# A change to a kernel

A Trainium2 kernel in raw Bass. Each change is traced through the code before it is run; then its result is given, and at the end why.

## The inputs

From the reference program:

~~~python
D_MODEL = 2048
BATCH = 1
SEQ = 256
DEPTH = 1
HEAD_DIM = 64
Q_BLOCK = 128
A_GROUPS = ((128, 1), (512, 4), (2048, 16))
A_HEADS_PER_GROUP = 4
A_HEADS = A_HEADS_PER_GROUP * len(A_GROUPS)
B_HEADS = 8
B_KV_HEADS = 2
B_WINDOW = 128
C_HEADS = 12
C_KV_HEADS = 2
CMP_BLOCK = 32
CMP_STRIDE = 16
CMP_HIDDEN = 256
SLC_BLOCK = 64
SLC_TOPK = 16
C_WINDOW = 512
N_BRANCHES = 3
D_FF = 5632
RMS_EPS = 1e-6
NEG_INF = -1e30
A_OUT = A_HEADS_PER_GROUP * HEAD_DIM
B_OUT = B_HEADS * HEAD_DIM
C_OUT = C_HEADS * HEAD_DIM
A_QKV_COLS = 3 * A_HEADS * HEAD_DIM
B_Q_COLS = B_HEADS * HEAD_DIM
B_KV_COLS = 2 * B_KV_HEADS * HEAD_DIM
C_Q_COLS = C_HEADS * HEAD_DIM
C_KV_COLS = 6 * C_KV_HEADS * HEAD_DIM
C_GATE_COLS = 3 * C_HEADS
GATE_COLS = N_BRANCHES * D_MODEL
IN_COLS = A_QKV_COLS + B_Q_COLS + B_KV_COLS + C_Q_COLS + C_KV_COLS + C_GATE_COLS + GATE_COLS
DEPTH_2 = 2
GRID_W = 64
D_MIX = D_MODEL
N_MIXERS = 4
D_GROUP = D_MIX // N_MIXERS
N_NA_HEADS = D_GROUP // HEAD_DIM
def setup_inputs(seed=0):
    out = dict(first_inputs(seed))
    for name, value in second_inputs(seed + 1).items():
        if name != "x":
            out[name + "_2"] = value
    return out
def setup_inputs(seed=0):
    import zlib
    import numpy as np
    out = dict(_drawn_inputs(seed))
    spreads = {}
    factors = {'qk_gain': 3.149,
     'sinks': 8.0,
     'cmp_pos': 8.0,
     'ffn2_norm': 2.83,
     'norm_g_2': 8.0,
     'b_ada_2': 7.006,
     'na_rel_bias_2': 8.0,
     'conv_b_2': 8.0,
     'conv_ln_g_2': 8.0,
     'conv_ln_b_2': 8.0,
     'final_g_2': 5.523}
    for name, (base, spread) in spreads.items():
        noise = np.random.default_rng([zlib.crc32(name.encode()), seed]).standard_normal(out[name].shape)
        drawn = base * np.exp(spread * noise) if base else spread * noise
        out[name] = __import__('jax').numpy.asarray(drawn.astype(out[name].dtype))
    for name, factor in factors.items():
        out[name] = (out[name] * factor).astype(out[name].dtype)
    return out
~~~

## The kernel

This version passes the check below. Parts that the changes do not touch are left out, as marked.

~~~python
from contextlib import ExitStack
from math import prod
import numpy as np
import concourse.bass as bass
from concourse import mybir
F32 = mybir.dt.float32
F32R = mybir.dt.float32r
ALU = mybir.AluOpType
ACT = mybir.ActivationFunctionType
AXX = mybir.AxisListType.X
P = 128
S = 256
TT = S // P
D = 2048
DC = D // P
FF = 5632
FC = FF // P
DH = 64
EPS = 1e-6
W2 = 2 * P
KC = 4
SLAB = KC * W2
RING = 4
SPLIT_FFN, SPLIT_MIX = 4, 3
WN, WK = 512, 2
DOWN = FC // WK
NCMP, CMP_STRIDE, CMP_END = 15, 16, 31
# ... lines 28 to 32 left out
FFN_SLABS, FFN_GROUPS = GU_SLABS + DOWN * DOWN_GROUPS, GU_GROUPS + DOWN_GROUPS
# ... lines 34 to 39 left out
S_F1, S_MIX = 0, FFN_SLABS
# ... lines 41 to 50 left out
    for first, groups, ups in ((G_F1, FFN_GROUPS, GU_GROUPS), (G_MIX, MIX_GROUPS, 0), (G_F2, FFN_GROUPS, GU_GROUPS),
                               (G_LAY[0], LAY_GROUPS, 0), (G_LAY[1], LAY_GROUPS, 0)):
# ... lines 53 to 119 left out
    half = DH // 2
# ... lines 121 to 152 left out
AT = 2 * SLAB
SILU = AT + 2 * FC * S
# ... lines 155 to 176 left out
NB = CY + 4 * S
LSQ = NB + 48 * DH
# ... lines 179 to 190 left out
FINAL_PARTS = ((0, 0, 1024), (0, 1024, 2048), (1, 0, 512), (1, 512, 1024), (1, 1024, 1536), (1, 1536, 2048))
# ... lines 192 to 209 left out
    def mark(self, *key):
        key = key[0] if len(key) == 1 else key
        self.n += 1
        self.marks[key] = self.n
        return self.handle, 1
    def after(self, *key):
        key = key[0] if len(key) == 1 else key
        return self.handle, self.marks[key] if self.final else 1
def build(nc, a, out, const, marks, final):
    ctx = ExitStack()
    with ctx:
# ... lines 221 to 224 left out
        def sem(name):
            return ctx.enter_context(nc.semaphore(name))
# ... lines 227 to 230 left out
        hx = sbr("h_split", [P, 2, DC, S])
# ... lines 232 to 277 left out
        ps = ctx.enter_context(nc.psum_tensor("ps", [P, 8, 512], F32))
        def u(start, *shape):
            v = U[0:shape[0], start:start + prod(shape[1:])]
            if len(shape) == 3:
                v = v.rearrange("p (a b) -> p a b", a=shape[1])
            if len(shape) == 4:
                v = v.rearrange("p (a b c) -> p a b c", a=shape[1], b=shape[2])
            return v
# ... lines 286 to 291 left out
        def pcol(name, j=0, n=1):
            return par[:, PCOL[name] + j:PCOL[name] + j + n]
# ... lines 294 to 307 left out
        def raw_part(l, i, m):
            if (l, i, m) == (0, 0, DC - 1):
# ... lines 310 to 317 left out
        def raw_source(l, b, c):
            if by_tensor(l, b):
                return raw_bank(l, b, c // 2)[:, c % 2, :]
            return raw_block(l, b)[:, c, :]
        def shifted(b):
            return u(LSQ + 1024 * (b % 2), P, 4, S)
        ident_in, const_in, gain_in, par_in, mix_in, late_in, small_in, final_in, out_done = (sem(n) for n in (
# ... lines 325 to 330 stand in the diff
        evacuated = sem("evacuated")
        silu_done = sem("silu_done")
        hi_done, lo_pool, lo_vec = sem("hi_done"), sem("lo_pool"), sem("lo_vec")
        act_hi, act_lo = sem("act_hi"), sem("act_lo")
        act_turned = sem("act_turned")
        ada_step, ada_load, ada_red = sem("ada_step"), sem("ada_load"), sem("ada_red")
        ada_split_done, ada_picked = sem("ada_split_done"), sem("ada_picked")
        block_turned = signal("block_turned")
        token_half, x_half, gained, h_rounded = (signal(n) for n in ("token_half", "x_half", "h_gained", "h_rounded"))
        h_ready, turned, squared, mean_done, root_done, rstd_ready, scaled, rounded = (signal(n) for n in (
            "h_ready", "x_turned", "squared", "mean_done", "root_done", "rstd_ready", "scaled", "rounded"))
# ... lines 342 to 354 left out
        def stage_view(n, chunks, cols):
            return stage[:, n % RING, 0:chunks * cols].rearrange("p (c w) -> p c w", c=chunks)
        def quarters(w, col, split=True, k0=0, k1=DC // KC):
# ... lines 358 to 437 left out
        nth, nth_pool, nth_vec, slot, before, _user, _k = {}, {}, {}, {}, {}, {}, 0
# ... lines 439 to 463 left out
        def slab_split(n):
            return (lo_vec, nth_vec[n]) if n in by_vector else (lo_pool, nth_pool[n])
        def released(n):
            return (slab_done, n + 1) if n in plain else slab_split(n)
        def slab_part(n, which, width=SLAB):
            return (ws if in_wide_ring(n) else narrow_ws)[:, slot[n], which, 0:width]
# ... lines 470 to 475 left out
        def gate_acc(f):
            return 1 - PAIR[(G_F1, G_F2)[f]]
        def turn_bank(r, b, half):
            return ps[:, (6 if r in (1, 2) or b % 2 == (r > 2) else 4) + half, :].rearrange("p (c s) -> p c s", c=2)
# ... lines 480 to 485 left out
        def turned_x(r, b, c):
            return h_plain[:, 1, 4 * b + c, :] if by_blocks(r, b) else turn_bank(r, b, c // 2)[:, c % 2, :]
# ... lines 488 to 587 left out
        def _(sp):
            def load(n):
                if n >= RING:
                    sp.wait_ge(*released(n - RING))
                for dst, src in slabs[n]:
                    sp.dma_start(dst, src).then_inc(slab_in[n % RING], 16)
            def load_ada(f, m):
                at = ADA_LOADS * f + m
                w = a["w_ada_2"][f].rearrange("(c p) n -> p c n", p=P)
                if at >= 2:
                    sp.wait_ge(ada_load, at - 1)
                b, k = m // 8, m % 8
                sp.dma_start(u(ADA_RING, P, 2, WK, WN)[:, m % 2], w[:, k * WK:(k + 1) * WK, b * WN:(b + 1) * WN]
                             ).then_inc(ada_in[m % 2], 16)
            def load_ffn(f, s0):
                for i in range(FFN_SLABS):
# ... lines 604 to 607 left out
                    if f == 0 and i == RING + 5:
                        load_small()
                    if f == 1 and i == ADA_AT[0]:
                        sp.wait_ge(evacuated, G_F2 - OUTG)
                    for m in range(ADA_LOADS):
                        if ADA_AT[m] == i:
# ... lines 614 to 620 stand in the diff
                    sp.dma_start(dst, src).then_inc(par_in, 16)
            def load_small():
                sp.dma_start(sinks[:, :], a["sinks"][0:1, :].partition_broadcast(P)).then_inc(small_in, 16)
                for l in range(2):
                    sp.dma_start(logit[:, l, :], a["ret_logit_fwd_2"][l:l + 1, :].partition_broadcast(P)).then_inc(small_in, 16)
                    sp.dma_start(logit[:, 2 + l, :], a["ret_logit_bwd_2"][l:l + 1, :].partition_broadcast(P)).then_inc(small_in, 16)
            def load_partners(l, q):
                half, c = DH // 2, 8 + 2 * (q - 10)
                sp.wait_ge(evacuated, G_LAY[l] + q + 1)
                for p in range(0, P, half):
                    other = p + half if p % DH < half else p - half
                    sp.dma_start(partners[q][p:p + half], lq[other:other + half, c:c + 2, :]).then_inc(partner_in, 16)
            load_ffn(0, S_F1)
# ... lines 634 to 636 left out
            for l in range(2):
                for n in range(S_LAY[l], S_LAY[l] + LAY_SLABS):
                    load(n)
                    k = n - S_LAY[l] - 6
                    if k == 0:
                        sp.wait_ge(*(h_ready.after("cat", 0, 2) if l else rstd_ready.after(3)))
                    if 0 <= k < 32:
                        for p in range(2 * k, 2 * k + 2):
                            sp.dma_start(bias_runs[p:p + 1], bias_row(l, p)).then_inc(bias_sp, 16)
# ... lines 646 to 648 left out
                    if l == 1 and n == S_LAY[l] + 4 * PIECE + 16:
                        sp.wait_ge(*h_ready.after("cat", 1, 2))
                        sp.dma_start(u(FINAL_B, P, D), a["final_g_2"].unsqueeze(0).partition_broadcast(P)).then_inc(final_in, 16)
            def store(k, done):
                T, lo, hi = FINAL_PARTS[k]
                sp.wait_ge(*done)
                sp.dma_start(out[0, T * P:(T + 1) * P, lo:hi], u(RES, P, TT, D)[:, T, lo:hi]).then_inc(out_done, 16)
# ... lines 656 to 659 left out
            sp.wait_ge(out_done, 16 * len(FINAL_PARTS))
        @block.gpsimd
        def _(pool):
            def rest(n):
                pool.wait_ge(hi_done, nth[n])
                nc.gpsimd.tensor_tensor(slab_part(n, 1, size(n)), stage[:, n % RING, 0:size(n)],
                                        slab_part(n, 0, size(n)).bitcast(F32), ALU.subtract).then_inc(lo_pool, 1)
            for n in range(S_END):
                if n == S_MIX + 8:
                    pool.wait_ge(slab_done, S_MIX)
# ... lines 670 to 673 left out
                if n == S_LAY[0] + MASKED:
                    pool.wait_ge(slab_done, S_LAY[0])
# ... lines 676 to 680 left out
                for l in range(2):
                    if n == S_LAY[l] + MASKED:
                        pool.wait_ge(*turned.after(3 + l, 3))
                        if l == 1:
                            pool.wait_ge(*h_ready.after("cat", 0, 2))
# ... lines 686 to 694 left out
        def _(pe):
            mm = nc.tensor.matmul
            def transpose(dst, src):
                n = src.shape[0]
                return nc.tensor.transpose(dst, src, ident[0:n, 0:n])
            def split_passes(bank, n, moving, first, last, chunks=KC, width=W2, col0=0, outs=2):
# ... lines 701 to 709 left out
                for c in range(outs):
                    for kk in range(chunks):
                        at = col0 + c * P
                        ins = mm(bank[:, c * S:(c + 1) * S], w[1][:, kk, at:at + P], moving(kk, 0),
# ... lines 714 to 727 left out
            def raw_product(l, q):
                r, g, n = 3 + l, G_LAY[l] + q, S_LAY[l] + 4 * q
                pe.wait_ge(evacuated, g - 1)
                for k in range(4):
                    if q == 0:
                        pe.wait_ge(*h_ready.after("raw", l, k))
                    w = [slab_part(n + k, i).rearrange("p (c w) -> p c w", c=KC) for i in range(2)]
                    pe.wait_ge(hi_done, nth[n + k])
# ... lines 736 to 740 left out
                    pe.wait_ge(*slab_split(n + k))
# ... lines 742 to 745 left out
                    last.then_inc(slab_done, 1)
                    if q == 0 and k == 0:
# ... lines 748 to 750 left out
                        turn_raw(l, 3, 1).then_inc(*turned.mark("raw", l, 3))
                    if q == 1:
                        turn_scaled(r, k)
                if q == 0:
                    pe.wait_ge(*vec_out.after("rdiag", l))
                    mm(ps[:, 5, 0:S], ones, u(LNX, P, S), start=True, stop=True).then_inc(*pe_out.mark("scales", l))
# ... lines 757 to 761 left out
            def first_product(g, n, r):
                def passes(k, which, i, first=False, last=False):
                    w = slab_part(n + k, which).rearrange("p (c w) -> p c w", c=KC)
                    for c in range(2):
                        for kk in range(KC):
                            ins = mm(acc(g)[:, c * S:(c + 1) * S], w[:, kk, c * P:(c + 1) * P], hx[:, i, KC * k + kk, :],
                                     start=first and c == 0 and kk == 0, stop=last and c == 1 and kk == KC - 1)
                    return ins
                def high(k):
                    pe.wait_ge(hi_done, nth[n + k])
                    pe.wait_ge(*rounded.after(r, k, 1))
                    passes(k, 0, 0, first=k == 0)
                    pe.wait_ge(*slab_split(n + k))
                    passes(k, 1, 0)
                def low(k):
                    pe.wait_ge(*h_ready.after(r, k))
                    passes(k, 0, 1, last=k == 3).then_inc(slab_done, 1)
# ... lines 779 to 784 left out
            def wide_passes(pair, n, stationary, first, last):
                w = [slab_part(n, i).rearrange("p (c w) -> p c w", c=WK) for i in range(2)]
                pe.wait_ge(hi_done, nth[n])
                for kk in range(WK):
                    for T in range(TT):
                        for i in range(2):
                            mm(ps[:, 2 * pair + T, :], stationary(kk, i)[:, T * P:(T + 1) * P], w[0][:, kk, :],
                               start=first and kk == 0 and i == 0, stop=False)
                pe.wait_ge(*slab_split(n))
                for kk in range(WK):
                    for T in range(TT):
# ... lines 796 to 801 stand in the diff
                for T in range(TT):
                    for kk in range(WK):
                        for i in range(2):
                            mm(ps[:, 2 * pair + T, :], stationary(kk, i)[:, T * P:(T + 1) * P], w[0][:, kk, :], start=False, stop=False)
                    if T == 0:
                        pe.wait_ge(*slab_split(n))
                    for kk in range(WK):
                        ins = mm(ps[:, 2 * pair + T, :], stationary(kk, 0)[:, T * P:(T + 1) * P], w[1][:, kk, :],
                                 start=False, stop=kk == WK - 1)
                    ins.then_inc(*(token_half.mark(r) if T == 0 else (slab_done, 1)))
            def tail_passes(pair, n, stationary, r):
                for T in range(TT):
                    for k in range(TAIL):
                        w = [slab_part(n + k, i).rearrange("p (c w) -> p c w", c=WK) for i in range(2)]
                        if T == 0:
                            pe.wait_ge(hi_done, nth[n + k])
                        for kk in range(WK):
                            for i in range(2):
                                mm(ps[:, 2 * pair + T, :], stationary(k, kk, i)[:, T * P:(T + 1) * P], w[0][:, kk, :], start=False, stop=False)
                        if T == 0:
                            pe.wait_ge(*slab_split(n + k))
                        for kk in range(WK):
                            ins = mm(ps[:, 2 * pair + T, :], stationary(k, kk, 0)[:, T * P:(T + 1) * P], w[1][:, kk, :],
                                     start=False, stop=k == TAIL - 1 and kk == WK - 1)
                        if T == 1:
                            ins.then_inc(slab_done, 1)
                        elif k == TAIL - 1:
                            ins.then_inc(*token_half.mark(r))
            def turn_x(r, b):
                if r > 0 and b > 0:
                    pe.wait_ge(*h_ready.after(r, b - 1))
                if r == 0 and b > 1:
                    pe.wait_ge(*h_ready.after(r, b - 2))
# ... lines 835 to 839 left out
                turn(r, b, x, 1).then_inc(*turned.mark(r, b))
            def turn(r, b, src, T):
                for c in range(4):
                    at = b * WN + c * P
                    last = transpose(turn_bank(r, b, c // 2)[:, c % 2, T * P:(T + 1) * P], src[:, T, at:at + P])
                return last
            def turn_scaled(r, b):
# ... lines 847 to 850 left out
                for T in range(TT):
                    pe.wait_ge(*scaled.after(r, b, T))
                    last = turn(r, b, y, T)
                last.then_inc(*turned.mark(r, b))
            def ada_reduce(f, b):
# ... lines 856 to 860 left out
                for i in range(2):
                    last = mm(ps[:, 4, :], ones_r[:, :], ada_split[:, i, :], start=i == 0, stop=i == 1)
                last.then_inc(ada_red, 1)
            def ffn(f, s0, g0, r):
# ... lines 865 to 867 left out
                            ada_reduce(f, b)
                for j in range(GU_GROUPS):
                    for side in range(2):
                        if side == 0 and j > 0:
                            pe.wait_ge(silu_done, GU_GROUPS * f + j)
                        elif g0 + j > 0:
# ... lines 874 to 884 stand in the diff
                                turn_x(2, 3)
                            between(n - s0)
                s1, g1 = s0 + GU_SLABS, g0 + GU_GROUPS
                for d in range(DOWN_GROUPS):
                    if d == 0:
                        pe.wait_ge(silu_done, GU_GROUPS * (f + 1))
# ... lines 891 to 893 left out
                    for q in range(DOWN):
# ... lines 895 to 897 left out
                        act_ = lambda kk, i, q=q: ats[:, i, (WK * q + kk) * S:(WK * q + kk + 1) * S]
# ... lines 899 to 906 left out
            def turn_late_params():
                pe.wait_ge(const_in, 16)
                pe.wait_ge(par_in, 16 * N_PAR)
                for t in range(1, len(PARAM_TILES)):
                    turn_params(t)
            pe.wait_ge(ident_in, 16)
# ... lines 913 to 922 stand in the diff
                    n = NORMED[p][1]
                    pe.wait_ge(*vec_out.after("psq_low", p))
                    if p > 1:
                        pe.wait_ge(*act_out.after("pln", max(q for q in NORMED if q < p)))
                    mm(ps[:, 5, 0:n * S], blocks_r[:, :], squares_split[:, p % 2, 0, 0:n * S], start=True, stop=False)
                    mm(ps[:, 5, 0:n * S], blocks_r[:, :], squares_split[:, p % 2, 1, 0:n * S], start=False, stop=True
# ... lines 929 to 941 left out
            def compression(p):
                if CMP_P0 <= p < CMP_P0 + CMP_STEPS:
# ... lines 944 to 946 left out
                    for q in range(2):
                        n = proj_at(p) + 4 + q
                        pe.wait_ge(*slab_loaded(n))
                        for kk in range(KC):
                            c = KC * (2 * half + q) + kk
                            last = mm(ps[hidden_rows(c % 2), 4, kv * W2:(kv + 1) * W2], u(CBLK + kv * 480, P, DC, 30)[:, c, :],
                                      stage_view(n, KC, W2)[:, kk, :], start=c < 2, stop=c >= DC - 2)
                        last.then_inc(slab_done, 1)
# ... lines 955 to 975 left out
                if p == CMP_P0 + CMP_STEPS + 3:
                    pe.wait_ge(*act_out.after("kcsq"))
                    mm(ps[:, 4, 0:NCMP], blocks, kcs[:, 0, :], start=True, stop=True).then_inc(*pe_out.mark("kcstat"))
            first_product(G_MIX, S_MIX, 1)
            pe.wait_ge(*vec_out.after("rdiag"))
            mm(ps[:, 5, 0:S], ones, u(LN, P, S), start=True, stop=True).then_inc(*pe_out.mark("rstd_b"))
# ... lines 982 to 1124 left out
            for l in range(2):
# ... lines 1126 to 1191 left out
                def square_product(k, moving):
# ... lines 1193 to 1198 left out
                    last.then_inc(slab_done, 1)
# ... lines 1200 to 1207 left out
                for p, q0, q1 in OUT_ORDER:
                    if q0 == 0:
                        pe.wait_ge(evacuated, g + p - 1)
                    for q in range(q0, q1):
                        if p == 0 and q in (0, 4, 6):
                            pe.wait_ge(*h_ready.after("cat", l, {0: 0, 4: 1, 6: 2}[q]))
# ... lines 1214 to 1222 left out
                        if l == 0 and (p, q) == (OUTG - 1, 3):
                            pe.wait_ge(evacuated, X_READY[4] - 1)
                            turn_raw(1, 2, 0)
                            turn_raw(1, 2, 1).then_inc(*turned.mark("raw", 1, 2))
# ... lines 1227 to 1235 left out
        def _(act):
            fn = nc.scalar.activation
            def chained(ins, *key):
                ins.then_inc(*act_out.mark(*key))
                act.wait_ge(*act_out.after(*key))
            act.dma_start(base[:, 0:P], const[:, 0:P]).then_inc(ident_in, 16)
            for b in range(4):
                cols = slice(b * WN, (b + 1) * WN)
                act.dma_start(x[:, 1, cols], a["x"][0, P:2 * P, cols]).then_inc(x_in[b], 16)
                if b == 0:
                    act.dma_start(rowbuf[0:16, 0, :], by_rows(a["ffn1_norm"][0])).then_inc(gain_in, 16)
# ... lines 1247 to 1249 left out
            def rounded_part(n):
                return fn(slab_part(n, 0, size(n)), stage[:, n % RING, 0:size(n)], ACT.Copy)
            def round_upto(n):
                while cursor[0] <= min(n, len(slabs) - 1):
                    m = cursor[0]
                    if m not in plain:
                        act.wait_ge(*slab_loaded(m))
                        if before[m] is not None:
                            act.wait_ge(slab_done, before[m] + 1)
                        rounded_part(m).then_inc(hi_done, 1)
                    cursor[0] += 1
            square_n = [0]
            def squares(r, b, tokens=range(TT)):
                if b == 3 and 0 in tokens:
                    nc.scalar.preload_act_table_set("sqrt_and_others")
                for T in tokens:
                    if r > 0 and b == 3 and T == 0:
                        act.wait_ge(*x_half.after(r))
                    elif r > 0:
# ... lines 1269 to 1275 stand in the diff
            def rstd_of(r):
                act.wait_ge(*mean_done.after(r))
                fn(root[:, r % 2, :], meansq[:, r % 2, :], ACT.Sqrt, bias=eps, scale=1.0 / D).then_inc(*root_done.mark(r))
            def round_h(r, b, gain):
                act.wait_ge(*(block_turned if by_blocks(r, b) else turned).after(r, b))
                for c in range(4):
                    m = 4 * b + c
                    last = fn(hx[:, 0, m, :], turned_x(r, b, c), ACT.Identity, scale=gain[:, m:m + 1])
                    if c % 2:
                        last.then_inc(*rounded.mark(r, b, c // 2))
            def round_raw(l, b):
                act.wait_ge(*(turned.after("raw", l, b) if by_tensor(l, b) else block_turned.after(3 + l, b)))
                for c in range(4):
                    m = 4 * b + c
                    last = fn(raw_part(l, 0, m)[:, 0:S], raw_source(l, b, c), ACT.Identity, scale=ascale[:, l, m:m + 1])
                    if c % 2:
                        last.then_inc(*rounded.mark("raw", l, b, c // 2))
            def gain_h(r, b, gain, shift):
                act.wait_ge(*turned.after(r, b))
                if b > 1:
                    act.wait_ge(*h_ready.after(r, b - 2))
                for c in range(4):
                    m = 4 * b + c
                    last = fn(shifted(b)[:, c, :], turn_bank(r, b, c // 2)[:, c % 2, :], ACT.Identity, scale=gain[:, m:m + 1],
# ... lines 1300 to 1302 left out
            def silu(f, j, s0, r):
                act.wait_ge(slab_done, s0 + 16 * j + 8)
# ... lines 1305 to 1307 left out
                for T in range(TT):
                    last = fn(u(SILU, P, TT, WN)[:, T, :], ps[:, 2 * gate_acc(f) + T, :], ACT.Silu, scale=rstd[:, r, T:T + 1])
# ... lines 1310 to 1314 left out
            def late_params():
                act.wait_ge(small_in, SMALL)
                fn(lgt[:, 0, :], logit[:, :, :].rearrange("p a b -> p (a b)"), ACT.Abs).then_inc(*act_out.mark("labs"))
                act.wait_ge(*act_out.after("labs"))
                fn(lgt[:, 1, :], lgt[:, 0, :], ACT.Exp, scale=-1.0).then_inc(*act_out.mark("lexp"))
                act.wait_ge(*vec_out.after("par", 2))
                fn(cact[:, :], pcol("c_2", 0, DC), ACT.Silu).then_inc(*act_out.mark("cact"))
            def ffn_act(f, s0, g0, r):
                for j in range(GU_GROUPS):
                    for q in range(16):
# ... lines 1325 to 1334 stand in the diff
                            rstd_of(2)
                        if (f, j, q) == (0, 0, 8):
                            act.wait_ge(const_in, 16)
                            fn(ones_r[:, :], ones, ACT.Copy).then_inc(*act_out.mark("ones"))
                            fn(blocks_r[:, :], blocks, ACT.Copy).then_inc(*act_out.mark("blocks"))
                            rstd_of(0)
                        if q == 11:
# ... lines 1342 to 1344 left out
                for i in range(DOWN * DOWN_GROUPS):
                    round_upto(s0 + GU_SLABS + i)
                    if i == 10:
                        round_act(f, GU_GROUPS - 1)
                    if i >= DOWN and i % DOWN == 6:
                        squares(r + 1, i // DOWN - 1)
                    if i >= DOWN and i % DOWN == 10:
                        if f == 0:
# ... lines 1353 to 1364 stand in the diff
            rstd_of(1)
            round_h(1, 3, pcol("mix_norm", 0, DC))
            for p in range(PROJ + 1):
                round_upto(proj_at(p + 1) + 2)
                if p < PROJ and p in NORMED:
                    c0, n, _ = NORMED[p]
                    act.wait_ge(evacuated, G_MIX + p + 1)
# ... lines 1372 to 1378 left out
                round_upto(proj_at(p + 1) + 3)
                if q in NORMED:
# ... lines 1381 to 1383 left out
                    if q == 10:
                        act.wait_ge(*pe_out.after("kcstat"))
                        fn(kcs[:, 1, :], ps[:, 4, 0:NCMP], ACT.Ln, bias=eps, scale=1.0 / DH).then_inc(*act_out.mark("kcln"))
                    chained(fn(u(LN + (q % 2) * 512, P, n * S), ps[:, 5, 0:n * S], ACT.Ln, bias=eps, scale=1.0 / DH), "pln", q)
                    if back:
                        act.wait_ge(*vec_out.after("qk", back[-1]))
                    fn(u(RS + (q % 2) * 512, P, n * S), u(LN + (q % 2) * 512, P, n * S), ACT.Exp, scale=-0.5).then_inc(*act_out.mark("prs", q))
                    if q == 10:
                        fn(kcs[:, 2, :], kcs[:, 1, :], ACT.Exp, scale=-0.5).then_inc(*act_out.mark("kcrs"))
# ... lines 1393 to 1400 left out
                if p == CMP_P0 + CMP_STEPS:
                    act.wait_ge(slab_done, proj_at(p))
# ... lines 1403 to 1471 left out
            for l in range(2):
# ... lines 1473 to 1481 left out
                for p in range(PIECE + 1):
# ... lines 1483 to 1490 left out
                    if 10 <= p < 18:
                        hh, e = p - 10, p % 2
                        act.wait_ge(*biased.after("na", l, hh))
                        for i in range(TT):
                            cols = na_e[:, e, i * S:(i + 1) * S]
# ... lines 1496 to 1541 left out
                for c in range(2):
                    act.wait_ge(*act_out.after("rln", l, c))
                    fn(u(LT1 + 512 * c, P, 512), u(LT1 + 512 * c, P, 512), ACT.Exp, scale=-0.5).then_inc(*act_out.mark("rrs", l, c))
# ... lines 1545 to 1551 left out
                for i in range(8 * OUTG):
                    round_upto(n + min(i + 4, 8 * OUTG - 1))
                    for p in range(OUTG):
                        if i == GATE_AT[p]:
                            act.wait_ge(*pe_out.after("gate_b", l, p))
                            fn(u(GATE_B, P, D)[:, p * WN:(p + 1) * WN], ps[:, 6 + p % 2, :], ACT.Copy).then_inc(*act_out.mark("gate_b", l, p))
# ... lines 1558 to 1562 left out
            for T, k in ((0, 1), (1, 5)):
                squares(5, 3, (T,))
                act.wait_ge(*mean_done.after(5, T))
                fn(root[:, 1, T:T + 1], meansq[:, 1, T:T + 1], ACT.Sqrt, bias=eps, scale=1.0 / D).then_inc(*root_done.mark(5, T))
                act.wait_ge(*rstd_ready.after(5, T))
                act.wait_ge(*vec_out.after("final", 3, T))
                cols = slice(*FINAL_PARTS[k][1:])
# ... lines 1570 to 1575 left out
        def _(dve):
            v = nc.vector
            def chained(ins, *key):
                ins.then_inc(*vec_out.mark(*key))
# ... lines 1580 to 1586 left out
                chained(v.tensor_scalar(half, meansq[:, r % 2, :], -0.5 / D, -0.5 * EPS, ALU.mult, ALU.add), "half", r)
# ... lines 1588 to 1597 left out
                chained(v.tensor_scalar(half, mean_T, -0.5 / D, -0.5 * EPS, ALU.mult, ALU.add), "half", 5, T)
# ... lines 1599 to 1604 left out
                    if t == T and k not in (1, 5):
                        part = u(RES, P, TT, D)[:, T, lo:hi]
                        v.tensor_scalar(part, part, rstd[:, 5, T:T + 1], None, ALU.mult).then_inc(*vec_out.mark("res", k))
            def rest_h(r, b, gain):
                for half in range(2):
                    dve.wait_ge(*rounded.after(r, b, half))
                    m = 4 * b + 2 * half
# ... lines 1612 to 1617 stand in the diff
                src = x[tokens, :, cols].rearrange("p t (c w) -> p t c w", c=4)
                dst = (raw_block(r - 3, b) if r >= 3 else h_plain[:, 1, 4 * b:4 * b + 4, :]).rearrange("p c (t s) -> p t c s", t=TT)
                if a == 0 and 0 in ks:
                    dve.wait_ge(evacuated, X_READY[r] - 3 + b)
                for k in ks:
                    part = slice(k * SQUARE, (k + 1) * SQUARE)
# ... lines 1624 to 1626 left out
            def shift_columns(l, ranges):
                for m0, m1 in ranges:
                    n = m1 - m0
                    if (l, m0) == (0, DC - 1):
# ... lines 1631 to 1638 left out
            def rest_raw(l, b):
                for half in range(2):
                    dve.wait_ge(*rounded.after("raw", l, b, half))
# ... lines 1642 to 1645 left out
                last.then_inc(*h_ready.mark("raw", l, b))
            def split_h(r, b):
                dve.wait_ge(slab_done, S_LAY[r - 3] + 4 * RAW_GROUPS - 4 + b + 1)
                for half in range(2):
                    m = 4 * b + 2 * half
                    dve.wait_ge(*gained.after(r, b, half))
                    v.tensor_copy(hx[:, 0, m:m + 2, :], shifted(b)[:, 2 * half:2 * half + 2, :]).then_inc(*h_rounded.mark(r, b, half))
                dve.wait_ge(*h_rounded.after(r, b, 1))
                v.tensor_tensor(hx[:, 1, 4 * b:4 * b + 4, :], shifted(b), hx[:, 0, 4 * b:4 * b + 4, :].bitcast(F32), ALU.subtract
                                ).then_inc(*h_ready.mark(r, b))
            def scale_x(r, b):
                for T in range(TT):
                    cols = slice(b * WN, (b + 1) * WN)
                    v.tensor_scalar(y[:, T, cols], x[:, T, cols], rstd[:, r, T:T + 1], None, ALU.mult).then_inc(*scaled.mark(r, b, T))
# ... lines 1660 to 1692 left out
            def ada(f, m):
# ... lines 1694 to 1698 left out
                if k == 0:
                    ins = v.tensor_scalar(total, w[:, 0, :], cact[:, 0:1], None, ALU.mult)
                else:
                    dve.wait_ge(ada_load, ADA_LOADS * f + m)
                    ins = v.scalar_tensor_tensor(total, w[:, 0, :], cact[:, 2 * k:2 * k + 1], total, ALU.mult, ALU.add)
# ... lines 1704 to 1923 left out
            def normalise(un):
                E, T, k = un["E"], un["T"], len(un["softmax"])
                dve.wait_ge(*expd.after(un["key"]))
                if un["kind"] == "c":
                    cols = of_heads(un, 2 * (T + 1) * P, NCMP)
# ... lines 1929 to 2033 left out
            for l in range(2):
# ... lines 2035 to 2039 left out
                def raw_evacuate(q):
# ... lines 2041 to 2046 left out
                    for c in range(2):
                        v.tensor_scalar(shift_out[:, c:c + 1], raw_out(l, q, c)[:, S:S + 1], 0.5, None, ALU.mult)
                        ins = v.tensor_tensor(parts[c], raw_out(l, q, c)[:, 0:S], rstd_b[:, :], ALU.mult)
                    ins.then_inc(evacuated, 1)
                    dve.wait_ge(evacuated, g0 + q + 1)
                    for c in range(2):
                        ins = v.tensor_scalar(parts[c], parts[c], 0.5, shift_out[:, c:c + 1], ALU.mult, ALU.add)
# ... lines 2054 to 2063 left out
                def taps(first_tap, last_tap):
                    for at in range(first_tap, min(last_tap, 4 * TAPS)):
# ... lines 2066 to 2068 left out
                        if k == 0:
                            ins = v.tensor_scalar(cy[:, c, :], src, col, pcol("conv_b_2", 4 * l + c), ALU.mult, ALU.add)
                        else:
                            dve.wait_ge(*vec_out.after("tap", l, c, k - 1))
                            ins = v.scalar_tensor_tensor(cy[:, c, :], src, col, cy[:, c, :], ALU.mult, ALU.add)
# ... lines 2074 to 2082 left out
                def evacuate(q):
# ... lines 2084 to 2086 left out
                    if q in (2, 3):
# ... lines 2088 to 2091 left out
                        ins = v.scalar_tensor_tensor(mid, u(LT2, P, 2, S), 1.0, mid, ALU.add, ALU.mult)
                    elif q in (4, 5):
                        ins = v.tensor_scalar(lq[:, c2:c2 + 2, :], k2, DH ** -0.5, None, ALU.mult)
                    elif q in (6, 7):
                        ins = v.tensor_copy(lq[:, 4 + c2:6 + c2, :], k2)
                    elif q in (8, 9, 14, 15):
                        ins = v.tensor_copy(u(LT1 + 512 * (q % 2), P, 512), bank)
                    elif q in (10, 11):
                        ins = v.tensor_scalar(lq[:, 8 + c2:10 + c2, :], k2, DH ** -0.5, None, ALU.mult)
                    elif q in (12, 13):
                        ins = v.tensor_copy(lq[:, 12 + c2:14 + c2, :], k2)
                    elif q in (16, 17):
                        ins = v.tensor_copy(fx[:, c2:c2 + 2, :], k2)
                    else:
                        dve.wait_ge(*act_out.after("lexp", l, q))
                        ins = v.scalar_tensor_tensor(lgate[:, 2 * (q - 18):2 * (q - 18) + 2, :], u(LT2, P, 2, S), 1.0, k2, ALU.add, ALU.mult)
# ... lines 2108 to 2128 left out
                def na_normalised(hh):
# ... lines 2130 to 2132 left out
                    for i in range(TT):
                        cols = na_e[:, e, i * S:(i + 1) * S]
# ... lines 2135 to 2139 left out
                def rotate(q):
                    c = 8 + 2 * (q - 10)
                    pair = lq[:, c:c + 2, :]
# ... lines 2143 to 2149 left out
                def diagonal(p):
# ... lines 2151 to 2155 left out
                    for k in range(2):
                        cols = gate_split[:, k, 4 * p:4 * p + 4].bitcast(F32).unsqueeze(2).broadcast_to([P, 4, P])
# ... lines 2158 to 2273 left out
                def residual(p):
                    dve.wait_ge(*act_out.after("gate_b", l, p))
                    cols = slice(p * WN, (p + 1) * WN)
# ... lines 2277 to 2335 left out
~~~

## The check

Each version is built for the chip and then run in the instruction-level simulator with its race detector on. The run must end, and the outputs must be finite and agree with the reference within bounds. A version can fail by a data race, a semaphore race, a deadlock, NaN or inf, wrong values, a read of memory that it has not written, or a refusal by the build. The simulator fills memory that was never written with NaN and refuses most reads of bytes that still belong to an earlier tile.

## Change 1, to the kernel above

~~~diff
--- before.py
+++ after.py
@@ -325,6 +325,7 @@
             "ident_in", "const_in", "gain_in", "par_in", "mix_in", "late_in", "small_in", "final_in", "out_done"))
         bias_sp, bias_pool, partner_in = sem("bias_sp"), sem("bias_pool"), sem("partner_in")
         x_in = [sem(f"x_in{b}") for b in range(4)]
+        x_first = sem("x_first")
         slab_in = [sem(f"slab_in{k}") for k in range(RING)]
         ada_in = [sem(f"ada_in{k}") for k in range(2)]
         slab_done = sem("slab_done")
@@ -614,7 +615,7 @@
                             load_ada(f, m)
             for b in range(4):
                 cols = slice(b * WN, (b + 1) * WN)
-                sp.dma_start(x[:, 0, cols], a["x"][0, 0:P, cols]).then_inc(x_in[b], 16)
+                sp.dma_start(x[:, 0, cols], a["x"][0, 0:P, cols]).then_inc(x_in[b] if b else x_first, 16)
                 load(b)
             def load_params(k0, k1):
                 for dst, src in PAR_LOADS[k0:k1]:
@@ -796,6 +797,22 @@
                         ins = mm(ps[:, 2 * pair + T, :], stationary(kk, 0)[:, T * P:(T + 1) * P], w[1][:, kk, :],
                                  start=False, stop=last and kk == WK - 1)
                 ins.then_inc(slab_done, 1)
+            def opening_passes(pair, n):
+                w = [slab_part(n, i).rearrange("p (c w) -> p c w", c=WK) for i in range(2)]
+                def sweep(i, k, first=False):
+                    for kk in range(WK):
+                        for T in range(TT):
+                            ins = mm(ps[:, 2 * pair + T, :], hx[:, k, kk, T * P:(T + 1) * P], w[i][:, kk, :],
+                                     start=first and kk == 0, stop=False)
+                    return ins
+                pe.wait_ge(hi_done, nth[n])
+                pe.wait_ge(*rounded.after(0, 0, 0))
+                sweep(0, 0, True)
+                turn_first(1)
+                pe.wait_ge(*h_ready.after(0, 0, "first"))
+                sweep(0, 1)
+                pe.wait_ge(*slab_split(n))
+                sweep(1, 0).then_inc(slab_done, 1)
             def last_passes(pair, n, stationary, r):
                 w = [slab_part(n, i).rearrange("p (c w) -> p c w", c=WK) for i in range(2)]
                 pe.wait_ge(hi_done, nth[n])
@@ -874,11 +891,14 @@
                             pe.wait_ge(evacuated, g0 + j if side else g0 - 1)
                         for q in range(8):
                             n = s0 + 16 * j + 8 * side + q
-                            if j == 0 and side == 0 and q % 2 == 0:
+                            if (f, j, side, q) == (0, 0, 0, 0):
+                                opening_passes(gate_acc(f), n)
+                                continue
+                            if j == 0 and side == 0 and (q % 2 == 0 or (f, q) == (0, 1)):
                                 pe.wait_ge(*h_ready.after(r, q // 2))
                             wide_passes(PAIR[g0] if side else gate_acc(f), n, lambda kk, i, q=q: hx[:, i, WK * q + kk, :], q == 0, q == 7)
-                            if (f, j, side) == (0, 0, 0) and q in (0, 1):
-                                turn_first(2 + q)
+                            if (f, j, side) == (0, 0, 0) and q in (1, 2):
+                                turn_first(1 + q)
                             if (f, j, side, q) == (0, 0, 1, 5):
                                 turn_late_params()
                             if (f, j, side, q) == (1, 0, 0, 1):
@@ -913,10 +933,15 @@
             def turn_first(b):
                 pe.wait_ge(x_in[b], 32)
                 turn_x(0, b)
-            turn_first(0)
+            pe.wait_ge(x_first, 16)
+            turn(0, 0, x, 0)
+            pe.wait_ge(x_in[0], 16)
+            for c in range(4):
+                last = transpose(turn_bank(0, 0, c // 2)[:, c % 2, P:S], x[:, 1, c * P:(c + 1) * P])
+                if c % 2:
+                    last.then_inc(*turned.mark(0, 0, c // 2))
             pe.wait_ge(gain_in, 16)
             turn_params(0)
-            turn_first(1)
             ffn(0, S_F1, G_F1, 0)
             def proj_lag(p):
                 if p in NORMED:
@@ -1269,7 +1294,7 @@
                         act.wait_ge(evacuated, X_READY[r] - 3 + b)
                     if square_n[0]:
                         act.wait_ge(*squared.after(square_n[0] - 1))
-                    dump = u(LSQ, P, WN) if r == 4 and b < 3 else ps[:, 7 if r in (1, 3) and b < 3 else 5, :]
+                    dump = u(SILU, P, WN) if r == 0 else u(LSQ, P, WN) if r == 4 and b < 3 else ps[:, 7 if r in (1, 3) and b < 3 else 5, :]
                     fn(dump, x[:, T, b * WN:(b + 1) * WN], ACT.Square, accum_out=ssq[:, r % 2, T, b:b + 1]
                        ).then_inc(*squared.mark(square_n[0]))
                     square_n[0] += 1
@@ -1325,10 +1350,8 @@
                         round_upto(s0 + 16 * j + q)
                         if j > 0 and q == 10:
                             round_act(f, j - 1)
-                        if (f, j) == (0, 0) and q in (4, 5):
-                            act.wait_ge(*h_ready.after(0, 3))
-                            squares(0, 2 * (q - 4))
-                            squares(0, 2 * (q - 4) + 1)
+                        if (f, j) == (0, 0) and q in (5, 6):
+                            squares(0, q - 3)
                         if (f, j, q) == (1, 0, 5):
                             squares(2, 3)
                         if (f, j, q) == (1, 0, 7):
@@ -1353,12 +1376,23 @@
                             round_h(1, i // DOWN - 1, pcol("mix_norm", 0, DC))
                         else:
                             round_raw(0, i // DOWN - 1)
+            round_upto(S_F1)
             act.wait_ge(*vec_out.after("par", 0))
-            for b in range(4):
-                if b > 1:
-                    round_upto(S_F1 + b)
-                round_h(0, b, pcol("ffn1_norm", 0, DC))
-                round_upto(S_F1 + b)
+            for c in range(4):
+                if c % 2 == 0:
+                    act.wait_ge(*turned.after(0, 0, c // 2))
+                last = fn(hx[:, 0, c, :], turned_x(0, 0, c), ACT.Identity, scale=pcol("ffn1_norm", c))
+                if c % 2:
+                    last.then_inc(*rounded.mark(0, 0, c // 2))
+            squares(0, 0)
+            round_upto(S_F1 + 1)
+            round_h(0, 1, pcol("ffn1_norm", 0, DC))
+            round_upto(S_F1 + 2)
+            squares(0, 1)
+            round_upto(S_F1 + 3)
+            round_h(0, 2, pcol("ffn1_norm", 0, DC))
+            round_upto(S_F1 + 4)
+            round_h(0, 3, pcol("ffn1_norm", 0, DC))
             ffn_act(0, S_F1, G_F1, 0)
             round_upto(S_MIX + 2)
             squares(1, 3)
@@ -1612,6 +1646,8 @@
                     for c in range(2):
                         last = v.scalar_tensor_tensor(hx[:, 1, m + c, :], turned_x(r, b, 2 * half + c), gain[:, m + c:m + c + 1],
                                                       hx[:, 0, m + c, :].bitcast(F32), ALU.mult, ALU.subtract)
+                    if (r, b, half) == (0, 0, 0):
+                        last.then_inc(*h_ready.mark(0, 0, "first"))
                 last.then_inc(*h_ready.mark(r, b))
             def turn_block(r, b, a, ks=range(P // SQUARE)):
                 tokens, cols = slice(a * SQUARE, (a + 1) * SQUARE), slice(b * WN, (b + 1) * WN)
~~~

### Trace

1. The hunks in order.
   - A new semaphore `x_first`.
   - SP's load of `x[:, 0, 0:512]` now increments `x_first` instead of `x_in[0]`.
   - New `opening_passes` for slab 0, on the two gate banks, with `turn_first(1)` inside it.
   - `ffn`: slab 0 of f=0 takes `opening_passes` and `continue`. q=1 gains a wait, and `turn_first(2)` and `turn_first(3)` move to q=1 and q=2.
   - PE prologue: block 0 is turned by token half, with marks `turned (0,0,0)` and `(0,0,1)`.
   - The `squares` dump for r=0 moves from PSUM bank 5 to `u(SILU, P, WN)`.
   - `ffn_act`: squares 2 and 3 go to q=5 and q=6, and the wait on `h_ready(0,3)` goes.
   - The ACT prologue is reordered.
   - `rest_h` gains the mark `h_ready (0,0,"first")`.

2. Semaphore values for x. ACT still posts 16 on `x_in[0]` through `x[:, 1, cols]`, and SP posts 16 on `x_first`. PE waits `x_first` 16 before `turn(0, 0, x, 0)`, then `x_in[0]` 16 before it reads `x[:, 1, ...]`. Could a wait for 32 on `x_in[0]` remain? The printed one is in `turn_first(b)`, now called only with 1, 2 and 3, whose semaphores still reach 32. Each wait asks for the full count from one DMA, or from both, so no partial count can satisfy it early.

3. Transposes of block 0. `turn_bank(0, 0, half)`: r is not 1 or 2, and `0 % 2 == False` holds, so the banks are 6 and 7. T=0 fills columns 0:P of chunks 0 to 3. T=1 fills P:S, with source `c*P`, which equals `b*WN + c*P` at b=0. The mark after c=1 covers bank 6 and the mark after c=3 covers bank 7. The Trainium skill's TensorE page says matmuls start and complete in program order, so the mark at c=1 also covers the earlier T=0 writes. ACT can read bank 6 while PE writes bank 7, which are different banks.

4. Who waits on the old key `turned (0,0)`? `round_h(0, 0, ...)` did, and its call is gone; the inline loop waits `turned.after(0, 0, c // 2)`. `rest_h` waits on `rounded`, whose keys (0,0,0) and (0,0,1) are still marked by the inline loop at c=1 and c=3. No printed line asks for the missing key; the left-out lines cannot be checked.

5. ACT and DVE on PSUM. After `rounded (0,0,0)` DVE reads bank 6 (chunks 0, 1) while ACT reads bank 7. After `rounded (0,0,1)` DVE reads bank 7 while ACT runs `squares(0, 0)`, which touches only `x`, `u(SILU)` and `ssq`. Block 1 uses banks 4 and 5. An early square into bank 5 would have met `turn_first(1)` there; the new dump avoids that.

6. `opening_passes`, arithmetic. `sweep(0,0)` is high weight by high h with `start` at kk=0 for each T; each T has its own bank, so each bank is started once. `sweep(0,1)` is high weight by low h, and `sweep(1,0)` is low weight by high h. These are the three products of `wide_passes`, with chunks `WK*0 + kk` = 0 and 1. `stop=False` suits q=0 of 8. The gate accumulators lie in banks 0 to 3, since `2 * pair + T` has pair 0 or 1, so `turn_first(1)` into 4 and 5 clears no accumulation bits there.

7. `opening_passes`, readiness. `hx[:, 0, 0:2]` is covered by `rounded.after(0,0,0)`. `hx[:, 1, 0:2]` is written by DVE for half 0 and covered by the "first" mark on the c=1 instruction; VectorE is strict FIFO. The weight high part is covered by `hi_done` and the low part by `slab_split`. At q=1 chunks 2 and 3 are needed: the added condition `(f, q) == (0, 1)` waits `h_ready.after(0, 0)`, posted after half 1. Without it q=1 would have been open; that line closes it.

8. The extra `h_ready` increment shifts every later value by one. The printed users all go through `mark` and `after`, so the recorded values shift with it. The mark is made inside the half loop, before `h_ready.mark(r, b)`, matching issue order.

9. `continue` at slab 0. It skips the other q tests, of which only the wait test (`q % 2 == 0`) holds at (0,0,0,0), and `between(0)`. The body of `between` is left out. The slab's `slab_done` increment is issued by the last sweep, so the count remains n+1.

10. Reuse of turn banks. `turn_first(2)` follows q=1 and `turn_x` waits `h_ready.after(0, 0)`, so both readers of banks 6 and 7 have finished. `turn_first(3)` follows q=2 and waits `h_ready.after(0, 1)`, which frees banks 4 and 5. Block 1 goes into 4 and 5 as their first x block. The bank of `turn_params(0)` is left out, but PE now passes `rounded.after(0,0,0)` first, and ACT issues that only after `vec_out.after("par", 0)`. That result is therefore already evacuated, a stronger order than the text before had.

11. Is there a cycle? ACT: slab 0, par 0, block 0, square 0, slab 1, block 1, slab 2, square 1, slab 3, block 2, slab 4, block 3. PE: turn 0, params 0, slab 0 with turn 1 in the middle, slab 1, turn 2, slab 2, turn 3, slab 3, then q=4 on `h_ready(0,2)` and q=6 on `h_ready(0,3)`.
   - Block 1 needs turn 1, which needs slab 0 high and `rounded (0,0,0)`; both are earlier on ACT.
   - Block 2 needs turn 2, hence slab 1 high, earlier.
   - Slab 4 needs `released(0)`, the split of slab 0, whose high part is done first. If its weight slot waits on `slab_done`, even a two-slot ring asks for 3, meaning slab 2 finished; PE reaches that with blocks 0 and 1 and slab 2 high, all earlier.
   - Block 3 needs turn 3, hence slab 2, earlier.

   On ACT, PE, SP and Pool this closes.

12. One new dependency: turn 2 now needs the low split of slab 1, and turn 3 that of slab 2. If DVE did one of those splits after `rest_h(0, 2)` or `rest_h(0, 3)`, a ring would form. The contents of `by_vector` and the DVE order are left out, so this stays unshown. Pool splits in slab order with a wait on `hi_done` alone at n=0 to 2 in the printed lines, and would be clear.

13. `squares` for r=0. Has x landed? `squares(0,0)` follows `turned (0,0,1)`, behind both x waits of PE. `squares(0,1)` follows `round_h(0,1)`, behind `x_in[1]` 32. 2 and 3 follow their round_h calls. The index order remains 0 to 7, so `squared` marks keep their meaning, and each square waits for its predecessor.

14. The dump in `u(SILU)`. The first 512 of the 1024 elements that `silu` writes are overwritten. Can a square meet that write? `squares(0,3)` is at q=6 and `rstd_of(0)` at q=8 waits `mean_done.after(0)`; `silu` scales by `rstd[:, 0, T]`, which needs the sums of all squares. The mean's own wait is left out, but `ssq` is its input under that order already. Nothing reads the dump before `silu` rewrites it. Whether a left-out early user shares that part of U is not visible; the printed region begins after the `ats` space, at `AT + 2*FC*S`.

15. The removed wait on `h_ready(0,3)` guarded bank 5 against DVE reads of block 3. With no square there for r=0, its purpose is gone. PE still waits `h_ready(0,3)` at q=6, and ACT's `silu` waits for `slab_done` 8, so later ACT work inherits the order. The square-root table preload still comes before `rstd_of(0)`.

16. Weighing. No printed line shows a fault. The riskiest new access is the read of `hx[:, 1, 0:2]` in `sweep(0, 1)`, closed by `pe.wait_ge(*h_ready.after(0, 0, "first"))`, with the q=1 read closed by the added wait. The remaining risk is a deadlock if DVE owns an early slab split late in its order, or an unseen user of the old keys or of the SILU space. The forecast is a pass.

Verdict before the run: it passes the check (chance of passing: 83 in 100).

### Result

The version passed the check. It also gave the right result on a Trainium2 chip.

## Why change 1 passed

A near version failed with a data race:

~~~text
RaceCondition: Single-core race (core 0)
READ(h_split) without proper synchronization with prior op WRITE(h_split) which is DVE instruction #4, but this READ is only synchronized with DVE instructions through #3.
Prior Instruction I-29344 : DVE TensorScalarPtr wait:S[rounded]>=2 out=[dt.float32r@h_split_set+4608:[[8192, 128], [1, 256]]] in=[dt.float32@ps_set+3584:[[4096, 128], [1, 256]], dt.float32@params_set+2:[[502, 128], [1, 1]], dt.float32@h_split_set+512:[[8192, 128], [1, 256]]] op0=AluOpType.mult reverse0=False op1=AluOpType.subtract reverse1=False apply_transpose=False is_tensor_scalar_addr=False is_scalar_tensor_tensor=True is_tensor_tensor_scan=False negate_second_output=False 
[cut]
~~~

From that version to this one:

~~~diff
--- before.py
+++ after.py
@@ -895,5 +895,5 @@
                                 opening_passes(gate_acc(f), n)
                                 continue
-                            if j == 0 and side == 0 and q % 2 == f:
+                            if j == 0 and side == 0 and (q % 2 == 0 or (f, q) == (0, 1)):
                                 pe.wait_ge(*h_ready.after(r, q // 2))
                             wide_passes(PAIR[g0] if side else gate_acc(f), n, lambda kk, i, q=q: hx[:, i, WK * q + kk, :], q == 0, q == 7)
~~~

The easiest break is slab 1. `opening_passes` takes slab 0 and ends in `continue`, so PE has waited only for `h_ready.after(0, 0, "first")`, marked after chunks 0 and 1. With q=1, `wide_passes` reads `hx[:, i, WK * q + kk, :]`, which is chunks 2 and 3. The term `(f, q) == (0, 1)` makes PE wait for `h_ready.after(0, 0)`, marked after half 1.

The near version tested `q % 2 == f`. For f=0 that holds only at even q, and the q=0 trip is skipped, so slab 1 had no wait on block 0's second half. The message fits. The prior write goes to `h_split_set+4608`, which is 4096 + 512, so low part, chunk 2. It reads PSUM at 3584, bank 7, and waits `rounded` >= 2. The reader is synchronised only through DVE #3. The message as printed does not show the reader; likely it is slab 1's matmul on the low part of chunk 2.

The deciding rule comes from the code and message: a mark covers the writes up to the instruction carrying it. With the same test, f=1 would wait at odd q and leave q=0 without this wait; its effect was not run.

The trace in hindsight. The forecast was right. Step 7 decided it: chunks 2 and 3 are read at q=1, and "Without it q=1 would have been open" is what the near version's race shows. 

Several steps rested on left-out lines: 4 (other users of the old key), 6 (the values in `PAIR`), 9 (`between`), 10 (the bank of `turn_params(0)`), 12 (`by_vector` and the DVE order) and 14 (`mean_done` and early users of the SILU space). For this build the pass settles the doubt of step 12: no ring forms through a DVE split. The build, where `after` looks its key up in `marks`, also met no missing key, and the simulator run found no race in the SILU space.

To carry over. When one block's ready mark is split so that a consumer can start on its first half, check that the next consumer waits for the full mark, above all where the trip that used to hold that wait is now skipped.
